# Ordering of the in-place multiply steps on the Vector engine in a hand-synchronised gated-GELU kernel

A Trainium2 kernel in Tile, reviewed for correctness before it was run.

## The reference

~~~python
import numpy as np
from scipy.special import erf
def setup_inputs():
    batch, seq, dim = (32, 512, 2048)
    return {'x': np.random.randn(batch, seq, dim).astype(np.float32)}
def reference(x: np.ndarray) -> np.ndarray:
    half_dim = x.shape[-1] // 2
    x1, x2 = (x[..., :half_dim].copy(), x[..., half_dim:].copy())
    gelu_x1 = 0.5 * x1 * (1 + erf(x1 / np.sqrt(2)))
    return (gelu_x1 * x2).astype(np.float32)
import numpy as _np_drawn
_drawn = setup_inputs
def setup_inputs():
    _np_drawn.random.seed(182683824)
    return _drawn()
~~~

## The kernel before

This version failed with a data race:

~~~text
RaceCondition: Single-core race (core 0)
WRITE(m0_tile) without proper synchronization with prior op READ(m0_tile) which is DVE instruction #1, but this WRITE is only synchronized with DVE instructions through #0.
Prior Instruction I-91 : DVE TensorTensor wait:S[gelu_done]>=1 out=[dt.float32@m0_tile_set:[[16384, 128], [1, 2048]]] in=[dt.float32@m0_tile_set:[[16384, 128], [2048, 2], [1, 1024]], dt.float32@m0_tile_set+1024:[[16384, 128], [2048, 2], [1, 1024]]] op=AluOpType.mult  update:S[mul_done]++1
Current Instruction I-94 : DVE TensorTensor wait:S[gelu_done]>=2 out=[dt.float32@m0_tile_set+2048:[[16384, 128], [1, 2048]]] in=[dt.float32@m0_tile_set+4096:[[16384, 128], [2048, 2], [1, 1024]], dt.float32@m0_tile_set+5120:[[16384, 128], [2048, 2], [1, 1024]]] op=AluOpType.mult  update:S[mul_done]++1
~~~

~~~python
from contextlib import ExitStack
import concourse.bass as bass
import concourse.tile as tile
from concourse import bass_utils, mybir
from concourse._compat import with_exitstack
GELU = mybir.ActivationFunctionType.Gelu
@with_exitstack
def kernel_body(
    ctx: ExitStack,
    tc: tile.TileContext,
    x: bass.AP,
    out: bass.AP,
):
    nc = tc.nc
    P = nc.NUM_PARTITIONS
    x_flat = x.flatten_outer_dims()
    out_flat = out.flatten_outer_dims()
    n_rows, dim = x_flat.shape
    half = dim // 2
    R = 8
    n_tiles = n_rows // (P * R)
    PAIRED = range(2, n_tiles - 2)
    def rows_of(flat, i):
        if i in PAIRED:
            first = (i - i % 2) * P * R
            block = flat[first : first + 2 * P * R, :]
            return block.rearrange("(p r) d -> p r d", p=P)[:, (i % 2) * R : (i % 2 + 1) * R, :]
        return flat[i * P * R : (i + 1) * P * R, :].rearrange("(p r) d -> p r d", p=P)
    bufs = [nc.alloc_sbuf_tensor(f"m{k}_tile", [P, 2 * R, half], x.dtype) for k in range(3)]
    def buf_of(i):
        return 1 if i % 2 else i % 4
    def x_rows(i, lo, hi, part):
        pairs = bufs[buf_of(i)][:, 2 * lo : 2 * hi, :].rearrange("p (r two) d -> p r two d", two=2)
        return pairs[:, :, part, :]
    def out_rows(i, lo, hi):
        at = (i % 2) * R
        return bufs[buf_of(i - i % 2)][:, at + lo : at + hi, :]
    first = [nc.alloc_semaphore(f"first{j}") for j in range(2)]
    ready = [nc.alloc_semaphore(f"ready{k}") for k in range(3)]
    gelu_done = nc.alloc_semaphore("gelu_done")
    mul_done = nc.alloc_semaphore("mul_done")
    tail_stored = nc.alloc_semaphore("tail_stored")
    opened = nc.alloc_semaphore("opened")
    scrap = nc.alloc_sbuf_tensor("scrap_tile", [8, 128], x.dtype)
    n = {sem.name: 0 for sem in [*first, *ready, gelu_done, mul_done, tail_stored, opened]}
    def counted(ins, sem, by):
        ins.then_inc(sem, by)
        n[sem.name] += by
    def load(i, lo, hi, sem):
        pairs = bufs[buf_of(i)][:, 2 * lo : 2 * hi, :].rearrange("p (r two) d -> p r (two d)", two=2)
        ins = nc.sync.dma_start(out=pairs, in_=rows_of(x_flat, i)[:, lo:hi, :])
        counted(ins, sem, 16)
        return ins
    def store(queue, i, lo, hi, sem):
        queue.wait_ge(mul_done, n[mul_done.name])
        counted(
            queue.dma_start(out=rows_of(out_flat, i)[:, lo:hi, :], in_=out_rows(i, lo, hi)),
            sem,
            16,
        )
    def store_pair(queue, i, sem):
        queue.wait_ge(mul_done, n[mul_done.name])
        base = (i - 1) * P * R
        both = out_flat[base : base + 2 * P * R, :].rearrange("(p r) d -> p r d", p=P)
        counted(queue.dma_start(out=both, in_=bufs[buf_of(i - 1)][:, :, :]), sem, 16)
    opening = nc.scalar.dma_start(out=scrap[:, :], in_=x_flat[:8, :128])
    counted(opening, opened, 16)
    for ins in (
        opening,
        load(0, 0, 4, first[0]),
        load(0, 4, 8, first[1]),
        load(1, 0, 8, ready[1]),
        load(2, 0, 8, ready[2]),
    ):
        tc.no_tile_sem_insts.add(ins.ins.name)
    tc.close()
    tc.compile()
    for i in range(n_tiles):
        k = buf_of(i)
        last = i == n_tiles - 1
        pieces = i == 0 or last
        steps = ((0, 2), (2, 4), (4, 8)) if pieces else ((0, 5), (5, 8))
        for lo, hi in steps:
            if i == 0 and lo % 4 == 0:
                nc.scalar.wait_ge(first[lo // 4], 16)
            elif lo == 0:
                nc.scalar.wait_ge(ready[k], n[ready[k].name])
            counted(
                nc.scalar.activation(out=x_rows(i, lo, hi, 0), in_=x_rows(i, lo, hi, 0), func=GELU),
                gelu_done,
                1,
            )
            nc.vector.wait_ge(gelu_done, n[gelu_done.name])
            counted(
                nc.vector.tensor_mul(
                    out=out_rows(i, lo, hi),
                    in0=x_rows(i, lo, hi, 0),
                    in1=x_rows(i, lo, hi, 1),
                ),
                mul_done,
                1,
            )
            if pieces and hi % 4 == 0:
                if last:
                    store(nc.sync, i, hi - 4, hi, tail_stored)
                else:
                    store(nc.scalar, i, hi - 4, hi, ready[0])
        if i == n_tiles - 2:
            store(nc.sync, i, 0, R, tail_stored)
        elif i == 1:
            store(nc.scalar, i, 0, R, ready[0])
        elif i % 2 and i in PAIRED:
            store_pair(nc.scalar, i, ready[buf_of(i - 1)])
        if i % 2 and i + 2 < n_tiles:
            nc.sync.wait_ge(mul_done, n[mul_done.name])
            load(i + 2, 0, R, ready[1])
            if i + 3 < n_tiles:
                a = buf_of(i + 3)
                nc.sync.wait_ge(ready[a], n[ready[a].name])
                load(i + 3, 0, R, ready[a])
    nc.scalar.wait_ge(opened, 16)
    nc.scalar.drain()
    for sem in (*first, *ready, opened):
        nc.scalar.sem_clear(sem)
    nc.vector.drain()
    nc.vector.sem_clear(gelu_done)
    nc.sync.sem_clear(mul_done)
    nc.sync.wait_ge(tail_stored, n[tail_stored.name]).then_inc(
        tail_stored, -n[tail_stored.name]
    )
_INS = ['x']
_OUTS = [((32, 512, 1024), 'float32')]
def kernel(**inputs):
    import numpy as _np
    import concourse.bacc as _bacc
    import concourse.tile as _tile
    from concourse import mybir as _mybir
    from concourse.bass_utils import run_bass_kernel_spmd as _run
    nc = _bacc.Bacc("TRN2", target_bir_lowering=False, num_devices=1)
    arrays, args = {}, []
    for name in _INS:
        a = _np.ascontiguousarray(inputs[name])
        if a.dtype.kind in "iu":
            a = a.astype(_np.int64)
        arrays[f"in_{name}_dram"] = a
        args.append(nc.dram_tensor(f"in_{name}_dram", a.shape, _mybir.dt.from_np(a.dtype), kind="ExternalInput").ap())
    for i, (shape, dtype) in enumerate(_OUTS):
        dt = _mybir.dt.from_np(_np.dtype(dtype))
        args.append(nc.dram_tensor(f"out_{i}_dram", shape, dt, kind="ExternalOutput").ap())
    with _tile.TileContext(nc) as tc:
        kernel_body(tc, *args)
    r = _run(nc, [arrays], core_ids=[0])
    got = tuple(r.results[0][f"out_{i}_dram"] for i in range(len(_OUTS)))
    return got[0]
~~~

## The change

The kernel computes GELU of the first half of each row times the second half. It streams 16 tiles through three SBUF buffers and packs the products of a pair into the even tile's buffer, so that two tiles can leave in one large store. Most multiplies write slots that an earlier multiply read, so the change makes every multiply after the first wait on `mul_done` for all earlier multiplies. The existing semaphores continue to order loads, GELUs and stores.

~~~diff
--- before.py
+++ after.py
@@ -89,8 +89,10 @@
                 nc.scalar.activation(out=x_rows(i, lo, hi, 0), in_=x_rows(i, lo, hi, 0), func=GELU),
                 gelu_done,
                 1,
             )
+            if n[mul_done.name]:
+                nc.vector.wait_ge(mul_done, n[mul_done.name])
             nc.vector.wait_ge(gelu_done, n[gelu_done.name])
             counted(
                 nc.vector.tensor_mul(
                     out=out_rows(i, lo, hi),
~~~

## The check

The check is the build for the chip, then a run in the instruction-level simulator with its race detector on. The run must end, and the outputs must be finite and agree with the reference within bounds. The ways it can end:

A. it passes
B. a data race: two accesses to the same memory (SBUF, PSUM or DRAM) that nothing orders, a PSUM bank conflict among them
C. a semaphore race: a wait that different increments can meet, or an increment or clear that is not ordered with a wait and can change what the wait sees
D. deadlock or hang: instructions wait on each other for ever, whether the build finds the cycle, the simulator stops, or the run times out
E. NaN or inf turns up in an output or on the way
F. wrong values: finite, but they differ from the reference by more than the check allows
G. a read of memory that was never written or still holds another tile's data, or an access out of bounds
H. the build refuses the kernel: no space, an operand or instruction that the hardware rules do not allow, or a check of the builder such as low-precision accumulation
I. the chip stops the program with an error

## The review, before the run

**The reported race.** For tile 0, `m0_tile` has 16 slots of 1024 floats. Step (0,2) reads slots 0–3 and writes 0–1. Step (2,4) reads 4–7 and writes 2–3, which the first multiply read. The Trainium skill ("VectorE: DVE Perf Modes") says that the DRAIN between back-to-back Vector instructions does not make a read-after-write safe; here the race report asks for order in a write after a read. The new `nc.vector.wait_ge(mul_done, n[mul_done.name])` waits for every multiply traced so far. It therefore also covers:
- (4,8) writing 4–7 after (2,4) read them;
- (5,8) writing 5–7 after (0,5) read 0–9;
- odd tiles writing slots 8–15 of the even buffer after its last multiply read them.

**Can the self-wait hang?** The count is taken before the current instruction's increment is added. Multiply k waits for k-1, and all of those are earlier on the same queue. The first is skipped by `if n[mul_done.name]`. The total is 3 + 14·2 + 3 = 34, and the last self-wait is for 33.

**Overlap inside one multiply.** Row r writes slot r and reads 2r and 2r+1, so writes never run ahead of reads in ascending order. An fp32 `tensor_tensor` has no two-port mode.

**ACT against DVE.** GELU on (lo,hi) touches even slots from 2lo upwards. Earlier multiplies of that tile stay below 2lo. Each multiply waits for all GELUs issued so far through `gelu_done`, which only ACT increments.

**Reuse of buffers.**
- Buffer 1: `load(i + 2, 0, R, ready[1])` follows a sync wait for every multiply of tile i.
- Buffers 0 and 2: the load of i+3 also waits on `ready[a]`, which includes the stores.
- `ready[0]` gets three stores (48) before load(4). The only wait in that span is for the full 48, so completion order among the three does not matter.
- After that, loads and stores on `ready[0]` and `ready[2]` strictly alternate, each issued after the previous total was waited for.
- `ready[1]` carries eight loads, 128 in all.

**Stores.** Each waits for the full `mul_done` count. Tile 0's early store reads slots 0–3 while the next multiply writes 4–7. Tile 14's store reads 0–7 while tile 15 writes 8–15.

**Layout.** In paired blocks, partition p holds 16 rows, the even tile rows 0–7 and the odd tile rows 8–15. `store_pair` writes slots 0–15 to the same rows. Tiles 0, 1, 14 and 15 use 8 rows per partition on both sides. Output rows are disjoint.

**Space and numerics.** Three 64 KiB buffers plus 512 bytes of scrap fit the roughly 208 KiB per partition. All data is fp32, and the Gelu function matches the erf form.

**Clears.** `gelu_done` is cleared after DVE has waited for all 34 and drained. `mul_done` is cleared by sync after it waited for 34. The new DVE waits end at 33, before the 34th increment, so that clear follows them. Scalar's last `mul_done` wait precedes the GELUs that feed the final multiplies. `tail_stored` totals 48, is waited for, then taken back to zero.

**Least trusted place.** `store_pair(nc.scalar, 13, ready[0])` raises `ready[0]` from 128 to 144, and no later wait asks for 144. Load(16) does not exist, and tiles 14 and 15 wait on `ready[2]` and `ready[1]`. Scalar then runs `nc.scalar.sem_clear(sem)` on it. The drain idles the engine and is no evidence that a DMA landed.

In time, the store starts beside load(15), which is the same 8 MiB. The clear comes after that load and about 7 µs of GELU, so the increment very probably lands first. Every wait on `ready[0]` is ordered before the clear: sync's 112 leads to load(12), and scalar waits for 128. No wait can be misled and no data depends on it. A detector that pairs clears with unobserved increments would still object. One wait for 144 before the clear would remove the doubt.

Chances: A 58%, B 8%, C 25%, D 3%, E 1%, F 2%, G 1%, H 1%, I 1%.

Forecast: A

## The result

The version failed with a semaphore race.

~~~text
SemaphoreRace: Activation (I-294) clears semaphore 102:ready0 from 144 to 0 but is not ordered after these increments of it, which may then land after it:
  Activation (I-259) (incremented it to 144)
~~~

## The repair

A later version passed the same check. Against the failing version:

~~~diff
--- before.py
+++ after.py
@@ -112,7 +112,7 @@
         elif i == 1:
             store(nc.scalar, i, 0, R, ready[0])
         elif i % 2 and i in PAIRED:
-            store_pair(nc.scalar, i, ready[buf_of(i - 1)])
+            store_pair(nc.scalar, i, ready[buf_of(i - 1)] if i + 3 < n_tiles else tail_stored)
         if i % 2 and i + 2 < n_tiles:
             nc.sync.wait_ge(mul_done, n[mul_done.name])
             load(i + 2, 0, R, ready[1])
~~~

## Why

**Which increment.** `bufs` shares three buffers over 16 tiles: `n_tiles` is 16384 rows / 1024 = 16, and `PAIRED` is 2 to 13. The value of `ready[0]`, counted through the loop:

- Trip 0 issues two stores and trip 1 issues one, each of 16, which makes 48. In trip 1 sync waits for 48 and load(4) takes it to 64.
- Trip 4 waits for 64. `store_pair` in trip 5 makes 80, sync waits for 80, and load(8) makes 96.
- Trip 8 waits for 96. `store_pair` in trip 9 makes 112, sync waits for 112, and load(12) makes 128.
- Trip 12 waits for 128. `store_pair` in trip 13 has `buf_of(12)` = 0, so it makes 144.

In every earlier case the wait for the pair store comes from `nc.sync.wait_ge(ready[a], n[ready[a].name])`, under `if i + 3 < n_tiles`. In trip 13 that test is 16 < 16, so no such wait is emitted. Trips 14 and 15 wait on `ready[2]` and `ready[1]`. No instruction in the kernel waits for 144.

**Why the clear is reported.** At the end scalar runs `nc.scalar.wait_ge(opened, 16)`, `nc.scalar.drain()` and then `nc.scalar.sem_clear(sem)` for each of `(*first, *ready, opened)`. The store was issued from scalar's own queue, but it runs on the DMA engines and its increment arrives when it completes. Neither program order on scalar nor the drain waits for that. The message says the same: the clear goes "from 144 to 0" and is not ordered after the Activation instruction that "incremented it to 144". By the count, that is the pair store for tiles 12 and 13.

"From 144" also says that in this run the increment had already landed. The tool objects to the missing order, not to an order it saw go wrong.

**The change under review.** The `wait_ge(mul_done, …)` on the Vector engine has nothing to do with this fault. The `store_pair` line and the clears were already in the earlier version, whose run ended at the data race. The new run does not report that race, and the version that passed keeps the wait.

**The repair.** The new argument is `ready[buf_of(i - 1)] if i + 3 < n_tiles else tail_stored`. Among the odd paired trips 3 to 13, only trip 13 takes the `else`. Two things follow:

- `ready[0]` now ends at 128, which scalar itself waited for in trip 12, so its clear is ordered after every increment.
- `tail_stored` now collects 16 (the pair), 16 (tile 14) and 32 (tile 15), which makes 64. The unchanged final line waits for `n[tail_stored.name]`, now 64, and takes that amount off with the same instruction.

This is a cure. The last pair store gains a wait for its full completion, which it did not have before. A `nc.scalar.wait_ge(ready[0], n[ready[0].name])` before the clears should also close it (not run).

**Not settled.** No run shows the increment landing after the clear, and none shows the earlier version getting as far as its clears.

## On a chip

It could do harm, though probably seldom. By the Trainium skill ("DMA: Bandwidth & Descriptors") each engine's increment lands only after its data and the semaphore must be 0 at first DMA use, so an increment after the clear would leave `ready[0]` above 0 and a later execution that reuses it could pass a wait early. That consequence is inferred from the page and the code; in the run shown the value had already reached 144 at the clear.

## The review in hindsight

The review named the exact place and the exact numbers: `store_pair(nc.scalar, 13, ready[0])`, 128 to 144, no wait for 144, and a drain that proves nothing about a DMA. It even wrote "A detector that pairs clears with unobserved increments would still object." It then forecast A and gave C 25%.

The step that went wrong was to let "so the increment very probably lands first" decide the forecast. That estimate held in the run, but it set transfer times against a question of order. Outcome C includes "an increment or clear that is not ordered with a wait", and the check runs a race detector. Once no wait for 144 could be quoted, likely timing could not close the suspicion. The run bears this out: the increment had landed and the version still failed.

"No wait can be misled and no data depends on it" was also too generous. It covers waits within this execution only. The output rows of tiles 12 and 13 depend on that store, and nothing in the kernel waited for it to finish.

## What to carry to other kernels

Before each semaphore clear, write down the semaphore's final count and find the wait for that full value that is ordered before the clear. A drain on the issuing engine, or a long stretch of other work, does not stand in for that wait when the increment comes from a DMA issued on `nc.scalar` or `nc.sync`.

In a rotating-buffer loop, look at the last trips. The wait for a store often sits in the code that reloads the buffer, and a guard such as `if i + 3 < n_tiles` drops it on the last use.
